# A change to a kernel

A Trainium2 kernel in raw Bass. Each change is traced through the code before it is run; then its result is given, and at the end why.

## The inputs

From the reference program:

~~~python
D_MODEL = 1024
BATCH = 1
SEQ = 512
DEPTH = 1
CHUNK = 64
QBLK = 128
A_QBLK = CHUNK
HEAD_DIM = 64
A_HEADS = 8
A_DIM = A_HEADS * HEAD_DIM
IDX_HEADS = 8
IDX_DIM = 64
TOPK_MAX = 256
B_HEADS = 8
B_DIM = B_HEADS * HEAD_DIM
C_HEADS = 4
C_HEAD_DIM = 128
C_DIM = C_HEADS * C_HEAD_DIM
N_MEM = 256
N_BRANCH = 3
D_FF = ((8 * D_MODEL // 3 + 255) // 256) * 256
REL_BUCKETS = 32
REL_MAX_DIST = 128
EPS = 1e-6
SPLIT_SIZES = (A_DIM, A_DIM, A_DIM, IDX_HEADS * IDX_DIM, IDX_DIM, IDX_HEADS,
               B_DIM, B_DIM, B_DIM, C_DIM, N_BRANCH * D_MODEL)
N_IN = sum(SPLIT_SIZES)
DEPTH_2 = 2
N_A = DEPTH_2 // 2
N_B = DEPTH_2 - N_A
PLE_DIM = 256
ROPE_THETA = 10000.0
A_HEADS_2 = 4
A_DQK = 128
A_DV = 256
A_QK = A_HEADS_2 * A_DQK
A_VW = A_HEADS_2 * A_DV
A_CONV = 4
A_CHUNK = 64
A_COLS = 2 * A_QK + 3 * A_VW + 2 * A_HEADS_2
B_KV_HEADS = 4
B_HD = 128
DILATED_GROUPS = ((128, 1), (512, 4), (2048, 16))
B_GROUPS = len(DILATED_GROUPS)
B_QW = B_GROUPS * B_KV_HEADS * B_HD
def setup_inputs(seed=0):
    out = dict(first_inputs(seed))
    for name, value in second_inputs(seed + 1).items():
        if name != "x":
            out[name + "_2"] = value
    return out
def setup_inputs(seed=0):
    import zlib
    import numpy as np
    out = dict(_drawn_inputs(seed))
    spreads = {}
    factors = {'b_gate': 8.0,
     'g_mem': 8.0,
     'g_mix_post': 3.319,
     'g_ffn_pre': 3.147,
     'g_ffn_post': 4.719,
     'hnorm_a_2': 3.598,
     'norm_kv_2': 8.0,
     'knorm_2': 8.0,
     'norm_b_2': 8.0,
     'qnorm_b_2': 8.0,
     'ple_norm_2': 7.307}
    for name, (base, spread) in spreads.items():
        noise = np.random.default_rng([zlib.crc32(name.encode()), seed]).standard_normal(out[name].shape)
        drawn = base * np.exp(spread * noise) if base else spread * noise
        out[name] = __import__('jax').numpy.asarray(drawn.astype(out[name].dtype))
    for name, factor in factors.items():
        out[name] = (out[name] * factor).astype(out[name].dtype)
    return out
~~~

## The kernel

This version passes the check below. Parts that the changes do not touch are left out, as marked.

~~~python
from contextlib import ExitStack
import math
import numpy as np
import concourse.bass as bass
from concourse import mybir
F32 = mybir.dt.float32
F32R = mybir.dt.float32r
ALU = mybir.AluOpType
ACT = mybir.ActivationFunctionType
AX_X = mybir.AxisListType.X
ds = bass.ds
P = 128
S = 512
NT = S // P
D = 1024
KD = D // P
SLAB = 2048
HALF = 512
# ... lines 19 to 30 left out
STAGES = [("mk", 2), ("mv", 2), ("cq", 2), ("ik", 1), ("iq", 2), ("aqk", 4), ("av", 2), ("bqk", 4),
# ... lines 32 to 37 left out
BASE, EV_A, EV_V, COUNT = {}, {}, {}, dict(STAGES)
# ... lines 39 to 41 left out
        BASE[name], EV_A[name], EV_V[name] = g, a, v
# ... lines 43 to 54 left out
NORMS = {n: i for i, n in enumerate(["mem", "x", "post", "ffn", "fpost", "a2", "g0", "kv3", "g1"])}
SQUARES = {"mem": 0, "x": 2, "post": 6, "ffn": 6, "fpost": 14, "a2": 14, "g0": 22, "kv3": 30, "g1": 38}
# ... lines 57 to 62 stand in the diff
        first = 2 * (BASE[SEAMS[name]] % 2)
# ... lines 64 to 66 left out
WIDE = {"v2": 2, "o2": 2, "z2": 2, "wout2": 2, "pg0": 2, "kv3": 2, "q3": 3, "wout3": 2, "pg1": 2}
# ... lines 68 to 101 left out
    dil = np.zeros((P, 4 * P), np.float32)
# ... lines 103 to 109 left out
LAG_T, LAG_OUT = 3, 4
# ... lines 111 to 113 left out
IK_W = 72
# ... lines 115 to 127 left out
def at(base, i, o, unroll=2):
    return base + o + unroll * i, (base + o) % 2, (base + o) // 2 + unroll // 2 * i
def over_slabs(eng, stage, body, first=0, count=None, unroll=2):
# ... lines 131 to 142 left out
def _program(nc, A, ctx):
    SB0 = 16512
    ARENA = 115
    def place(name, kib, words, dtype=F32, parts=P):
        return nc.alloc_sbuf_tensor_at(name, [parts, words], dtype, offset=SB0 + int(kib * 1024))
    def arena(name, kib, words, dtype=F32, parts=P):
        return place(name, ARENA + kib, words, dtype, parts)
    def sem(name):
        return ctx.enter_context(nc.semaphore(name))
# ... lines 152 to 156 left out
    h_hi = place("h_hi", 64, KD * S, F32R)
    h_lo = place("h_lo", 80, KD * S, F32R)
    sq = place("sq", 96, len(SQ) * P)
    dil = place("dil", 99.5, 4 * P)
# ... lines 161 to 164 left out
    def small(name, words):
        t = place(name, SMALL[0], words)
        SMALL[0] += -(-words * 4 // 32) * 32 / 1024
        assert SMALL[0] <= ARENA
        return t
# ... lines 170 to 180 left out
    em_col = small("em_col", 16)
    den = small("den", 16)
# ... lines 183 to 189 stand in the diff
    ROW = NT * D
# ... lines 191 to 205 left out
    yb_hi, yb_lo = arena("yb_hi", 16, 4 * S, F32R), arena("yb_lo", 24, 4 * S, F32R)
    bv = arena("bv", 64, NT * HALF)
# ... lines 208 to 216 left out
    bias = arena("bias", 66, 8 * S)
# ... lines 218 to 223 stand in the diff
    rows_out = arena("rows_out", 0, ROW)
    f_hi, f_lo = arena("f_hi", 0, NF * S, F32R), arena("f_lo", 44, NF * S, F32R)
    ff_sig, ff_prod = arena("ff_sig", 88, S), arena("ff_prod", 90, S)
    y_hi, y_lo = [ya_hi, yb_hi, yc_hi], [ya_lo, yb_lo, yc_lo]
# ... lines 228 to 244 left out
    k3, v3 = arena("k3", 40, NT * HALF), arena("v3", 32, NT * HALF)
    k3T, z3T = arena("k3T", 24, 4 * S), arena("z3T", 40, 4 * S)
    q3 = [arena(f"q3{g}", 48 + 8 * g, NT * HALF) for g in range(3)]
    q3T = arena("q3T", 0, 12 * S)
    rope_gc, rope_gs = arena("rope_gc", 72, NT * P), arena("rope_gs", 74, NT * P)
    rope_u = [arena("rope_u0", 76, HALF), arena("rope_u1", 82, HALF)]
# ... lines 251 to 256 stand in the diff
    far = [arena(f"far{a}", 86 + a, 2 * P) for a in range(4)]
    far_sum = arena("far_sum", 64, 16 * P)
    w_own, w_other, w_gap, w_factor = ([arena(f"{n}{x}", 90 + x + 0.125 * i, 32) for x in range(2)] for i, n in enumerate(("own", "other", "gap", "factor")))
# ... lines 260 to 263 left out
    banks = ctx.enter_context(nc.psum_tensor("banks", [P, 8, 512], F32))
    flat = banks[:].rearrange("p b n -> p (b n)")
    scratch = nc.dram_tensor("bias_scratch", (8, SPAN), F32, kind="Internal")
    row_scratch = nc.dram_tensor("row_scratch", (4, S), F32, kind="Internal")
    v_scratch = nc.dram_tensor("v_scratch", (S, HALF), F32, kind="Internal")
    near_scratch = [nc.dram_tensor(f"near_scratch{x}", (S, 4), F32, kind="Internal") for x in range(2)]
    far_scratch = [nc.dram_tensor(f"far_scratch{x}", (S, 4), F32, kind="Internal") for x in range(2)]
# ... lines 271 to 278 left out
    hi_made, lo_made, slab_used = sem("hi_made"), sem("lo_made"), sem("slab_used")
    ev_a, ev_v = sem("emptied_by_scalar"), sem("emptied_by_vector")
# ... lines 281 to 288 left out
    at_log, at_neg, at_exp, at_norm = sem("logits"), sem("logits_negated"), sem("exponents"), sem("probs")
    at_tr, at_trc, at_out, at_hi, at_lo = (sem(n) for n in ("probs_T", "probs_T_copied", "attn_out", "attn_hi", "attn_lo"))
    selected = sem("selected")
# ... lines 292 to 297 stand in the diff
    merge_step, ffn_step = sem("merge_step"), sem("ffn_step")
    lo_merged, lo_ffn, cv_mul = sem("merged_lo_made"), sem("ffn_lo_made"), sem("conv_first_silu")
# ... lines 300 to 305 left out
    rp_sq, rp_ms, rp_rs, rp_done, rp_T, rp_Tc = (sem(n) for n in (
        "rope_squares", "rope_ms", "rope_rs", "rope_done", "rope_T", "rope_T_copied"))
    v_out, v_in = sem("values_out"), sem("values_by_residue_in")
    k_turned = sem("keys_by_residue")
    dl_log, dl_min, dl_exp, dl_sum = (sem(n) for n in ("dilated_logits", "dilated_minima", "dilated_exps", "dilated_far_sums"))
    st_out, st_in = sem("statistics_out"), sem("statistics_in")
# ... lines 312 to 318 left out
    def slot_of(tensor, slot, words=SLAB):
        return tensor[:, slot * SLAB:slot * SLAB + words]
    def wait_tile(eng, stage, t, c=0):
# ... lines 322 to 332 left out
        return SQUARES[norm] + ((3, 4, 7, 8) if pre else (1, 2, 5, 6))[t]
# ... lines 334 to 340 stand in the diff
        at_ = 4 * (4 * far_unit + i) + 2 * s + h % 2
        return buf[x][:, at_:at_ + 1]
# ... lines 343 to 345 left out
    def logit_bank(pair):
        return 6 + pair % 2 if pair < 4 else pair % 4
# ... lines 348 to 353 left out
    def _(sp):
        first = slot_of(raw, 0).rearrange("p (k c) -> p k c", k=KD)
# ... lines 356 to 363 left out
        def load(stage, pieces, first=0, count=None, unroll=2):
            def body(i, s, j):
                g, slot, _ = at(BASE[stage], i, s, unroll)
                if BASE[stage] + s >= 2:
                    sp.wait_ge(lo_made, g - 1)
                for dst, src in pieces(slot, s, j):
                    sp.dma_start(dst, src).then_inc(slab_in[slot], 16)
            over_slabs(sp, stage, body, first, count, unroll)
        def columns(w, c0, rows=D, width=256):
            kt = rows // P
            def pieces(slot, s, j):
                dst = slot_of(raw, slot, kt * width).rearrange("p (k c) -> p k c", k=kt)
# ... lines 376 to 386 stand in the diff
                    sp.dma_start(dst[:, q:q + 2], w[row + q * P:row + (q + 2) * P, HALF * c:HALF * (c + 1)].rearrange("(k p) c -> p k c", p=P)
                                 ).then_inc(slab_in[g % 2], 16)
# ... lines 389 to 392 left out
        def index_pieces(slot, s, j):
            dst = slot_of(raw, slot, KD * IK_W).rearrange("p (k c) -> p k c", k=KD)
# ... lines 395 to 397 left out
        for row, v in ((40, A["norm_b_2"]), (48, A["ple_norm_2"][0]), (56, A["ple_norm_2"][1]), (V_BGATE, A["b_gate"])):
# ... lines 399 to 428 left out
        def gate_pieces(slot, s, j):
            dst = slot_of(raw, slot, KD * P).rearrange("p (k c) -> p k c", k=KD)
# ... lines 431 to 436 left out
        load_wide("z2", A["w_in_a_2"][:, 3072:4096])
        load_wide("wout2", A["w_out_a_2"])
# ... lines 439 to 448 stand in the diff
                sp.wait_ge(r_cols, 8 + 4 * c + t + 1)
                sp.dma_start(A["out"][t * P:(t + 1) * P, HALF * c:HALF * (c + 1)], R3[:, t, HALF * c:HALF * (c + 1)]).then_inc(out_done, 16)
        sp.wait_ge(out_done, 128)
    @block.gpsimd
    def _(pool):
# ... lines 454 to 469 left out
        def lo_quarter(g, quarter, piece_made=None):
            c = slice((g % 2) * SLAB + quarter * SLAB // 4, (g % 2) * SLAB + (quarter + 1) * SLAB // 4)
            if g < BASE["cq"] and quarter < 2:
                pool.wait_ge(first_half_hi, g + 1)
            else:
                pool.wait_ge(hi_made, g + 1)
            ins = pool.tensor_tensor(w_lo[:, c], raw[:, c], w_hi[:, c].bitcast(F32), ALU.subtract)
            if quarter == 3:
                ins.then_inc(lo_made, 1)
            elif piece_made is not None:
                ins.then_inc(piece_made, 1)
# ... lines 481 to 553 left out
        for quarter in range(4):
# ... lines 555 to 557 left out
        for quarter in range(4):
# ... lines 559 to 590 left out
        pool.wait_ge(rp_Tc, 4)
        for h in range(4):
            pool.tensor_copy(k3R[:, h * S:(h + 1) * S].rearrange("p (c j) -> p j c", c=4),
# ... lines 594 to 606 stand in the diff
        root("g1")
        split_lo(BASE["pp1"] + 1, SLABS)
    @block.tensor
    def _(pe):
        def mm(out, lhsT, rhs, start, stop, **kw):
            return pe.matmul(out, lhsT, rhs, start=start, stop=stop, **kw)
        def mm3(out, l_hi, l_lo, r_hi, r_lo, start, stop):
            mm(out, l_hi, r_hi, start, False)
            mm(out, l_hi, r_lo, False, False)
            return mm(out, l_lo, r_hi, False, stop)
# ... lines 617 to 638 left out
        def wait_slab(stage, i, s, j, unroll=2, whole=True):
            g, slot, _ = at(BASE[stage], i, s, unroll)
            for ev, table, share in ((ev_a, EV_A, 0), (ev_v, EV_V, 1)):
                if stage in WHOLE or SHARES.get(stage, (1, 1))[share] == 0:
                    pe.wait_ge(ev, table[stage])
                elif BASE[stage] + s >= 2:
                    pe.wait_ge(ev, table[stage] + j - 1)
            if whole:
                pe.wait_ge(lo_made, g + 1)
            return slot
# ... lines 649 to 664 left out
        def in_quarters(stage, s, ready=None):
# ... lines 666 to 674 left out
        def gemm_T(stage, x_hi, x_lo, kt=KD, tok=S, first=0, count=None, after=None, whole=True):
# ... lines 676 to 687 left out
        def gemm_wide(stage, c, x_hi, x_lo, half, kt=KD, ready=None, bank_free=None, between=None, after_tile=None):
# ... lines 689 to 711 left out
        def gemm_rows(stage, x_hi, x_lo, kt=KD, tok=S, width=256, first=0, count=None, after=None, between=None, whole=True, begun=0):
# ... lines 713 to 786 left out
        slot = wait_slab("ik", 0, 0, 0)
        hi, lo = (slot_of(w, slot, KD * IK_W).rearrange("p (k c) -> p k c", k=KD) for w in (w_hi, w_lo))
# ... lines 789 to 796 left out
        for step in range(16 + LAG_OUT):
# ... lines 798 to 864 left out
        for step in range(32 + LAG_OUT):
# ... lines 866 to 873 left out
                pair_outputs(step - LAG_OUT - 1)
# ... lines 875 to 894 stand in the diff
            rows = slice(64 * (h % 2), 64 * (h % 2) + 64)
# ... lines 896 to 899 left out
        def stick_sums(h, part, pairs):
            for jt, kt in pairs:
                off = (kt - jt) * P
                ins = mm(stick_tiles(h)[jt][:, off:], sums_r[:, 0:P] if jt == kt else sums_r[:, P:2 * P],
                         part[:, TILE_AT[kt]:TILE_AT[kt] + TILE_N[kt]], False, part is sp_lo and kt == NT - 1, skip_group_check=True)
# ... lines 905 to 916 stand in the diff
            pe.wait_ge(at_lo, 8)
            pe.wait_ge(ev_a, EV_A["bv"] + 1)
            pe.wait_ge(ev_v, EV_V["bv"] + 1)
            stick_z_mm(0, (1, 3, 2))
# ... lines 921 to 927 stand in the diff
                        pe.wait_ge(st_a, 2 * (step - 2) + n + 1)
                    stick_z_mm(step, tiles)
            if step == 3:
                pe.wait_ge(ev_a, EV_A["gate"])
                pe.wait_ge(ev_v, EV_V["gate"])
            if step >= 3 and step % 2 == 1:
                stick_pair((step - 3) // 2)
# ... lines 935 to 942 stand in the diff
                pe.wait_ge(st_sp, 2 * h + 1)
# ... lines 944 to 961 stand in the diff
                gate_slab(i, s)
        def gemm_whole(stage, x_hi, x_lo, ready=None, ahead_of_last=None):
# ... lines 964 to 1067 left out
        for step in range(1, 4 + 1):
# ... lines 1069 to 1116 left out
        def normalised_0():
            pe.wait_ge(ev_v, EV_V["kv3"] + 4)
# ... lines 1119 to 1123 left out
                  bank_free=lambda t: pe.wait_ge(t_lo, TR["kv3"] + t + 1), after_tile={(0, 2): columns_1})
# ... lines 1125 to 1131 stand in the diff
                    ins = pe.transpose(banks[:, 4 * half + h, t * P:(t + 1) * P], src[:, t * HALF + h * P:t * HALF + (h + 1) * P], const("ident"))
                ins.then_inc(rp_T, 1)
        def rope_copied(group):
            return lambda b: pe.wait_ge(rp_Tc, 4 * group + b + 1)
        def rows_of_p1():
            pe.wait_ge(ev_v, EV_V["q3"] + 8)
# ... lines 1138 to 1149 left out
        free = rope_copied(2)
        def z_steps(s, first, stop):
            g = BASE["z3"] + s
            hi, lo = (slot_of(w, g % 2).rearrange("p (k c) -> p k c", k=KD) for w in (w_hi, w_lo))
            for n in range(first, stop):
                b, k = divmod(n, KD)
                ins = mm3(banks[:, 4 + 2 * s + b, :], hi[:, k, b * P:(b + 1) * P], lo[:, k, b * P:(b + 1) * P],
                          h_hi[:, k * S:(k + 1) * S], h_lo[:, k * S:(k + 1) * S], k == 0, k == KD - 1)
            if stop == 2 * KD:
                ins.then_inc(slab_used, 1)
        def pair_of_logits(pair):
            bank = logit_bank(pair)
            for b in range(2):
                x, far_unit, h, i = unit_of(2 * pair + b)
                c0 = 256 * b
                if far_unit:
                    for w in (1, 2):
                        ins = mm(banks[:, bank, c0 + (w - 1) * P:c0 + w * P], q3T[:, (4 * w + h) * S + i * P:(4 * w + h) * S + (i + 1) * P],
                                 k3R[:, h * S + i * P:h * S + (i + 1) * P], True, True)
                else:
                    k0 = max(0, (i - 1) * P)
                    ins = mm(banks[:, bank, c0:c0 + (i + 1) * P - k0], q3T[:, h * S + i * P:h * S + (i + 1) * P],
                             k3T[:, h * S + k0:h * S + (i + 1) * P], True, True)
            ins.then_inc(dl_log, 1)
# ... lines 1174 to 1200 stand in the diff
            if group >= 2:
                pe.wait_ge(dp_copied, group - 1)
            bank = 4 + group % 2
# ... lines 1204 to 1246 left out
        for group in range(2, 6):
# ... lines 1248 to 1257 left out
        for group in range(8, 12):
# ... lines 1259 to 1269 left out
    def _(act):
# ... lines 1271 to 1278 left out
        def link(ins):
            links[0] += 1
            ins.then_inc(chain_a, 1)
            act.wait_ge(chain_a, links[0])
        def split_hi(i, stage, s, unroll=2):
            if BASE[stage] + s + 1 >= SLABS:
                return
            g, slot, turn = at(BASE[stage], i, s + 1, unroll)
            words = {BASE["ik"]: KD * IK_W, BASE["gt2"]: KD * P}.get(BASE[stage] + s + 1, SLAB)
            act.wait_ge(slab_in[slot], 32 * (turn + 1))
            if BASE[stage] + s + 1 >= 2:
                act.wait_ge(slab_used, g - 1)
            act.activation(slot_of(w_hi, slot, words), slot_of(raw, slot, words), ACT.Copy).then_inc(hi_made, 1)
        def each_slab(stage, empty, first=0, count=None, unroll=2, split_first=True):
# ... lines 1293 to 1304 left out
        def to_T(dst, tok=S, scale=1.0, shift=0):
# ... lines 1306 to 1308 left out
        def to_rows(dst, width, tiles=NT):
# ... lines 1310 to 1334 left out
        def split_group(stage, c, split_first=True):
# ... lines 1336 to 1351 left out
        def transposed_hi(name, tiles, gain, dst, tok=S, first=0):
# ... lines 1353 to 1361 left out
        def copy_probs(u, dst, n, tr=None):
# ... lines 1363 to 1437 left out
        for step in range(16 + LAG_OUT):
# ... lines 1439 to 1458 left out
        for step in range(32 + LAG_OUT):
# ... lines 1460 to 1476 left out
        for step in range(8 + 2):
            if step < 8:
# ... lines 1479 to 1485 left out
                    made.append(chained(act.activation(e[:, c], z[:, c], ACT.Abs)))
# ... lines 1487 to 1492 stand in the diff
                    act.activation(e[:, c], e[:, c], ACT.Ln, bias=1.0).then_inc(st_ln, 1)
                if 1 <= step <= 8:
                    h = step - 1
                    act.wait_ge(st_r, 2 * h + n + 1)
                    act.activation(stick_a[h % 4][:, c], flat[:, stick_at(h) + c.start:stick_at(h) + c.stop], ACT.Exp).then_inc(st_a, 1)
            if step == 0:
                act.wait_ge(slab_used, BASE["bv"] + 2)
# ... lines 1500 to 1502 left out
            if step >= 3 and step % 2 == 1:
                pair = (step - 3) // 2
# ... lines 1505 to 1526 stand in the diff
        def scaled_rows(norm, first):
            act.wait_ge(n_rs, PRE_ROOTS[norm])
            for t in range(first, NT):
                m = NT * NORMS[norm] + t
                act.activation(xs[:, t * D:(t + 1) * D], R3[:, t], ACT.Copy, scale=rstd[:, m:m + 1]).then_inc(n_xs_act, 1)
# ... lines 1532 to 1626 left out
        for step in range(4 + 2):
# ... lines 1628 to 1690 left out
        def rope_scale(group):
            src, emptied = (k3, EV_V["kv3"]) if group == 0 else (q3[group - 1], EV_V["q3"] + 4 * (group - 1))
            act.wait_ge(rp_rs, group + 1)
            for t in range(NT):
                act.wait_ge(ev_v, emptied + t + 1)
                for h in range(4):
                    x = src[:, t * HALF + h * P:t * HALF + (h + 1) * P]
                    ins = act.activation(x, x, ACT.Copy, scale=head_rs[:, 4 * t + h:4 * t + h + 1])
            ins.then_inc(rp_done, 1)
        def rope_copies(group):
# ... lines 1701 to 1728 stand in the diff
        def copy_turned(group):
            act.wait_ge(dp_tr, group + 1)
            if group >= 3:
                act.wait_ge(dp_pv, group - 2)
            n = (3 * P, 4 * P, 4 * P)[group % 3]
            act.activation(prob3T[group % 3][:, 0:n], banks[:, 4 + group % 2, 0:n], ACT.Copy).then_inc(dp_copied, 1)
# ... lines 1735 to 1743 left out
            wait_tile(act, "kv3", t, 1)
# ... lines 1745 to 1756 left out
        rope_scale(2)
# ... lines 1758 to 1794 stand in the diff
    @block.vector
    def _(dve):
        links = [0]
        def link(ins):
            links[0] += 1
            ins.then_inc(chain_v, 1)
            dve.wait_ge(chain_v, links[0])
        def each_slab(stage, empty, first=0, count=None):
            def body(i, s, j):
                g, slot, _ = at(BASE[stage], i, s)
# ... lines 1805 to 1807 left out
        def to_T(dst, tok=S, scale=1.0):
# ... lines 1809 to 1811 left out
        def to_rows(dst, width, tiles=NT):
# ... lines 1813 to 1840 left out
        def scaled_rows(norm, root_no, src, dst, tiles=NT):
# ... lines 1842 to 1851 left out
        def transposed_lo(name, tiles, gain, hi, lo, tok=S, first=0):
# ... lines 1853 to 1894 left out
        scale_c = 128.0 ** -0.5
# ... lines 1896 to 1917 left out
        for step in range(16 + LAG_OUT):
# ... lines 1919 to 1935 left out
        for step in (14, 15):
# ... lines 1937 to 1960 left out
        for n, (stage, s, empty) in enumerate(to_empty):
# ... lines 1962 to 1972 left out
        for step in range(32 + LAG_OUT):
# ... lines 1974 to 1990 left out
        for step in range(8 + 2):
            for n, c in enumerate((LATER, FIRST)) if step < 8 else ():
# ... lines 1993 to 2010 left out
                dve.tensor_tensor(sp_lo[:, c], sp_raw[:, c], sp_hi[:, c].bitcast(F32), ALU.subtract).then_inc(st_sl, 1)
            if step == 0:
                dve.wait_ge(slab_used, BASE["bv"] + 2)
                to_rows(bv, HALF)(0, 1, 1, (BASE["bv"] + 1) % 2)
# ... lines 2015 to 2039 stand in the diff
# ... lines 2040 to 2157 left out
        for step in range(4 + 2):
# ... lines 2159 to 2251 left out
        dve.wait_ge(ev_v, EV_V["kv3"] + 4)
        rope_tables(P)
        transposed_lo("b3", KD, V_GAIN["b3"], h_hi, h_lo)
        for t in (1, 3):
            wait_tile(dve, "kv3", t, 1)
            dve.tensor_scalar(v3[:, t * HALF:(t + 1) * HALF], banks[:, 4 + t, :], root_of("kv3", t), None, ALU.mult).then_inc(ev_v, 1)
        rope_rows(1)
# ... lines 2259 to 2270 stand in the diff
            dve.wait_ge(dl_log, u // 2 + 1)
            if far_unit:
# ... lines 2273 to 2283 stand in the diff
        def pairs_of(buf):
            return buf.rearrange("p (n h) -> p n h", h=2)
        def gaps(x):
            dve.wait_ge(st_in, 32 * (x + 1))
# ... lines 2288 to 2297 left out
        def scaled_probs(h):
            for t in range(NT):
                dve.tensor_scalar(near_at(h, t), near_at(h, t), share_at(h, 0, t), None, ALU.mult).then_inc(dp_norm, 1)
            dve.wait_ge(dl_sum, 4 * h + 4)
            for c in range(4):
                buf = far_sum[:, (4 * h + c) * P:(4 * h + c + 1) * P]
                dve.tensor_scalar(buf, buf, share_at(h, 1, c), None, ALU.mult).then_inc(dp_norm, 1)
        def head_result(h):
            y, hi, lo = prob_y[:], y3_hi[:, h * S:(h + 1) * S], y3_lo[:, h * S:(h + 1) * S]
            dve.wait_ge(dp_pv, 3 * h + 3)
            dve.wait_ge(at_lo, 8 + h)
            dve.tensor_tensor(y, banks[:, 6 + h % 2, :], z3T[:, h * S:(h + 1) * S], ALU.mult).then_inc(at_y, 1)
# ... lines 2310 to 2330 stand in the diff
        for h in (2, 3):
# ... lines 2332 to 2364 left out
~~~

## The check

Each version is built for the chip and then run in the instruction-level simulator with its race detector on. The run must end, and the outputs must be finite and agree with the reference within bounds. A version can fail by a data race, a semaphore race, a deadlock, NaN or inf, wrong values, a read of memory that it has not written, or a refusal by the build. The simulator fills memory that was never written with NaN and refuses most reads of bytes that still belong to an earlier tile.

## Change 1, to the kernel above

~~~diff
--- before.py
+++ after.py
@@ -57,6 +57,7 @@
 SCALED = {"x": 0, "ffnA": 4, "ffnB": 4, "a2A": 7, "a2B": 7, "g0": 10, "b3": 11, "g1": 15}
 SCALED_BY_ACT = {("ffnB", 3): 1, ("a2B", 3): 2, ("g0", 1): 3, ("g0", 2): 4, ("g0", 3): 5, ("g1", 1): 6, ("g1", 2): 7, ("g1", 3): 8}
 PRE_ROOTS = {"ffn": 9, "a2": 16, "g0": 17, "g1": 19}
+DILATED_ORDER = (1, 2, 0)
 SEAMS = {"ffnA": "ffn_in", "a2A": "gt2"}
 def transposed_bank(name, k):
     if name in SEAMS:
@@ -183,7 +184,7 @@
     den_inv = small("den_inv", 16)
     head_ss = small("head_ss", 16)
     head_ms = small("head_ms", 16)
-    head_rs = small("head_rs", 16)
+    head_rs, head_ns = small("head_rs", 16), small("head_ns", 16)
     top8 = small("top8", 24)
     def const(name):
         return sq[:, SQ[name] * P:(SQ[name] + 1) * P]
@@ -218,6 +219,7 @@
     offset = [arena(f"offset{a}", 53 + 2 * a, S) for a in range(2)]
     prob = [arena(f"prob{a}", 82 + 2 * a, S) for a in range(4)]
     probT = [place(f"probT{a}", 99.5 + 2 * a, S) for a in range(2)]
+    early_logits, early_up = (place(n, 99.5 + 2 * a, S) for a, n in enumerate(("early_logits", "early_up")))
     merged_hi, merged_lo = arena("merged_hi", 48, KD * S, F32R), arena("merged_lo", 64, KD * S, F32R)
     gate = [arena(f"gate{a}", 80 + 2 * a, S) for a in range(2)]
     term, summed = arena("term", 84, S), arena("summed", 86, S)
@@ -251,6 +253,7 @@
     rope_sq = arena("rope_sq", 84, NT * HALF)
     p_rows2 = arena("p_rows2", 78, NT * 256)
     pT2_hi, pT2_lo = arena("pT2_hi", 48, 2 * S, F32R), arena("pT2_lo", 52, 2 * S, F32R)
+    z3_sig = arena("z3_sigmoid", 8, 4 * S)
     k3R = place("k3_residues", 101.5, 4 * S)
     v3R = arena("v3_residues", 56, NT * HALF)
     near = [arena(f"near{h}", 72 + 3.5 * h, 7 * P) for h in range(4)]
@@ -292,6 +295,7 @@
     sums_made, st_sl = sem("sums_constants"), sem("stick_sp_lo")
     at_y = sem("attn_bank_read")
     mask_made, offset_made = sem("masks_made"), sem("offset_made")
+    early_gate_done, early_out = sem("early_gate_logits_done"), sem("early_gate_block_copied")
     st_z, st_ln, st_sp, st_r, st_a, st_am, st_pv, st_hi, st_lo = (sem(n) for n in (
         "stick_z", "stick_ln", "stick_sp", "stick_r", "stick_a", "stick_masked", "stick_pv", "stick_hi", "stick_lo"))
     cv, cv_sig = sem("conv_done"), sem("conv_sig")
@@ -334,7 +338,7 @@
     def near_at(h, t):
         return near[h][:, (2 * t - 1) * P if t else 0:(2 * t + 1) * P]
     def unit_of(u):
-        x, far_unit, n = u // 16, u % 16 // 8, u % 8
+        x, far_unit, n = u // 16, 1 - u % 16 // 8, u % 8
         return x, far_unit, 2 * x + n // 4, n % 4
     def stat_at(buf, u, s):
         x, far_unit, h, i = unit_of(u)
@@ -376,11 +380,11 @@
                 src = w[:, ds(c0 + width * j, width)].rearrange("(k p) c -> p k c", p=P)
                 return [(dst[:, q:q + kt // 2], src[:, q:q + kt // 2]) for q in (0, kt // 2)]
             return pieces
-        def load_wide(stage, w):
+        def load_wide(stage, w, order=(0, 1, 2)):
             per = COUNT[stage] // WIDE[stage]
             for s in range(COUNT[stage]):
                 g = BASE[stage] + s
-                c, row = s // per, s % per * HALF
+                c, row = order[s // per], s % per * HALF
                 dst = slot_of(raw, g % 2).rearrange("p (k c) -> p k c", k=4)
                 sp.wait_ge(lo_made, g - 1)
                 for q in (0, 2):
@@ -439,10 +443,25 @@
         load("pp0", full_rows(A["w_ple_2"][0]))
         load_wide("pg0", A["w_ple_gate_2"][0])
         load_wide("kv3", A["w_kv_2"])
-        load_wide("q3", A["w_in_b_2"][:, 0:3 * HALF])
+        load_wide("q3", A["w_in_b_2"][:, 0:3 * HALF], order=DILATED_ORDER)
+        sp.wait_ge(ev_a, EV_A["kv3"] + 2)
+        sp.wait_ge(ev_v, EV_V["kv3"] + 6)
+        sp.dma_start(v_scratch.ap().rearrange("(t p) f -> p t f", p=P), v3[:].rearrange("p (t f) -> p t f", t=NT)).then_inc(v_out, 16)
         load("z3", columns(A["w_in_b_2"], 3 * HALF))
+        sp.wait_ge(v_out, 16)
+        sp.wait_ge(rp_T, 12)
+        sp.dma_start(v3R[:], v_scratch.ap().rearrange("(j c) f -> j (c f)", c=4)).then_inc(v_in, 16)
         load_wide("wout3", A["w_out_b_2"])
+        def statistics(x):
+            sp.wait_ge(dl_exp, 16 * (x + 1))
+            sp.dma_start(near_scratch[x].ap().rearrange("(t p) w -> p t w", p=P), w_own[x][:, 0:16].rearrange("p (t w) -> p t w", t=NT)).then_inc(st_out, 16)
+            sp.dma_start(far_scratch[x].ap().rearrange("(j c) w -> j (c w)", c=4), w_own[x][:, 16:32]).then_inc(st_out, 16)
+            sp.wait_ge(st_out, 32 * (x + 1))
+            sp.dma_start(w_other[x][:, 0:16].rearrange("p (t w) -> p t w", t=NT), far_scratch[x].ap().rearrange("(t p) w -> p t w", p=P)).then_inc(st_in, 16)
+            sp.dma_start(w_other[x][:, 16:32], near_scratch[x].ap().rearrange("(j c) w -> j (c w)", c=4)).then_inc(st_in, 16)
+        statistics(0)
         load("pp1", full_rows(A["w_ple_2"][1]))
+        statistics(1)
         load_wide("pg1", A["w_ple_gate_2"][1])
         for c in range(2):
             for t in range(NT):
@@ -594,13 +613,15 @@
                              k3T[:, h * S:(h + 1) * S].rearrange("p (j c) -> p j c", c=4)).then_inc(k_turned, 1)
         split_lo(BASE["z3"], BASE["z3"] + 2)
         rope_root(3)
+        pool.wait_ge(rp_T, 16)
         for n in range(16):
-            u = 16 * (n // 8) + 8 + n % 8
+            u = 16 * (n // 8) + n % 8
             buf = far[n % 4]
             pool.wait_ge(dl_exp, u + 1)
             pool.tensor_tensor(far_sum[:, n * P:(n + 1) * P], buf[:, 0:P], buf[:, P:2 * P], ALU.add).then_inc(dl_sum, 1)
-            if n in (1, 3, 5, 7):
-                lo_quarter(BASE["wout3"], n // 2)
+            if n == 7:
+                for quarter in range(4):
+                    lo_quarter(BASE["wout3"], quarter)
         for quarter in range(4):
             lo_quarter(BASE["wout3"] + 1, quarter)
         split_lo(BASE["wout3"] + 2, BASE["pp1"] + 1)
@@ -875,20 +896,37 @@
             products_beside(BESIDE_A, step)
         def gate_weights(slot):
             return (slot_of(w, slot, 12 * P).rearrange("p (k c) -> p k c", k=12) for w in (w_hi, w_lo))
-        def gate_logits(slot, first, stop):
+        def gate_logits(slot, bank, first, stop):
             hi, lo = gate_weights(slot)
             for k in range(first, stop):
-                mm3(banks[:, 2 * slot, :], hi[:, k], lo[:, k], h_hi[:, k * S:(k + 1) * S], h_lo[:, k * S:(k + 1) * S], k == 0, k == KD - 1)
-        def gate_slab(i, s, up_free=None, begun=0):
+                ins = mm3(banks[:, bank, :], hi[:, k], lo[:, k], h_hi[:, k * S:(k + 1) * S], h_lo[:, k * S:(k + 1) * S], k == 0, k == KD - 1)
+            return ins
+        def gate_up(slot, bank, s, first, stop):
+            hi, lo = gate_weights(slot)
+            for k in range(first, stop):
+                ins = mm3(banks[:, bank, :], hi[:, KD + k], lo[:, KD + k], y_hi[s % 3][:, k * S:(k + 1) * S],
+                          y_lo[s % 3][:, k * S:(k + 1) * S], k == 0, k == 3)
+            return ins
+        def gate_slab(i, s):
             slot = wait_slab("gate", i, s, s + 6 * i, 6)
-            hi, lo = gate_weights(slot)
-            gate_logits(slot, begun, KD)
-            if up_free is not None:
-                up_free()
-            for k in range(4):
-                ins = mm3(banks[:, 2 * slot + 1, :], hi[:, KD + k], lo[:, KD + k], y_hi[s % 3][:, k * S:(k + 1) * S],
-                          y_lo[s % 3][:, k * S:(k + 1) * S], k == 0, k == 3)
-            ins.then_inc(slab_used, 1)
+            gate_logits(slot, 2 * slot, 0, KD)
+            gate_up(slot, 2 * slot + 1, s, 0, 4).then_inc(slab_used, 1)
+        EARLY = BASE["gate"] % 2
+        def early_products(first, stop):
+            for n in range(first, stop):
+                if n == 0:
+                    pe.wait_ge(lo_made, BASE["gate"] + 1)
+                    pe.wait_ge(ev_v, EV_V["gate"])
+                if n < KD:
+                    ins = gate_logits(EARLY, 1, n, n + 1)
+                    if n == KD - 1:
+                        ins.then_inc(early_gate_done, 1)
+                else:
+                    if n == KD:
+                        pe.wait_ge(early_out, 1)
+                    ins = gate_up(EARLY, 1, 0, n - KD, n - KD + 1)
+                    if n == KD + 3:
+                        ins.then_inc(slab_used, 1)
         def stick_tiles(h):
             return [flat[:, stick_at(h) + TILE_AT[kt]:stick_at(h) + TILE_AT[kt] + TILE_N[kt]] for kt in range(NT)]
         def stick_z_mm(h, tiles):
@@ -905,12 +943,12 @@
             return ins
         def stick_pair(p):
             pe.wait_ge(st_am, 2 * p + 2)
-            if p >= 2:
-                pe.wait_ge(st_lo, p - 1)
+            if p >= 1:
+                pe.wait_ge(st_lo, p)
             for kt in range(NT):
                 for b in range(2):
                     h = 2 * p + b
-                    ins = mm(banks[64 * b:64 * b + 64, p % 2, kt * P:], bv[:, kt * HALF + h * 64:kt * HALF + (h + 1) * 64],
+                    ins = mm(banks[64 * b:64 * b + 64, 0, kt * P:], bv[:, kt * HALF + h * 64:kt * HALF + (h + 1) * 64],
                              stick_a[h % 4][:, TILE_AT[kt]:TILE_AT[kt] + TILE_N[kt]], kt == 0, kt == NT - 1, skip_group_check=True)
             ins.then_inc(st_pv, 1)
         def first_stick_z():
@@ -921,7 +959,10 @@
             stick_z_mm(0, (0,))
         gemm_rows("bv", h_hi, h_lo, count=1, begun=KD)
         gemm_rows("bv", h_hi, h_lo, first=1, count=1, between=first_stick_z)
+        BEFORE_Z = {2: (2, 3), 3: (4, 5), 4: (6, 7), 6: (8, 9), 7: (10, 12)}
+        BEFORE_FIRST = {1: (0, 2), 2: (3, 4), 3: (5, 6), 4: (7, 8), 6: (9, 10)}
         for step in range(1, 8 + 2):
+            early_products(*BEFORE_Z.get(step, (0, 0)))
             if step < 8:
                 for n, tiles in enumerate(((1, 3, 2), (0,))):
                     if step >= 2:
@@ -935,8 +976,9 @@
             if step == 1:
                 pe.wait_ge(sums_made, 1)
             if step == 8:
-                pe.wait_ge(st_a, 14)
-                gate_logits(wait_slab("gate", 0, 0, 0, 6), 0, 2)
+                pe.wait_ge(early_out, 2)
+                pe.wait_ge(lo_made, BASE["gate"] + 2)
+                gate_logits(1 - EARLY, 1, 0, 3)
             if step <= 8:
                 h = step - 1
                 later = [(jt, kt) for kt in range(1, NT) for jt in range(1, kt + 1)]
@@ -944,18 +986,23 @@
                 stick_sums(h, sp_hi, later)
                 pe.wait_ge(st_sl, 2 * h + 1)
                 stick_sums(h, sp_lo, later).then_inc(st_r, 1)
+                early_products(*BEFORE_FIRST.get(step, (0, 0)))
                 if step == 8:
-                    gate_logits(BASE["gate"] % 2, 2, 3)
+                    gate_logits(1 - EARLY, 1, 3, 4)
                 first = [(0, kt) for kt in range(NT)]
                 pe.wait_ge(st_sp, 2 * h + 2)
                 stick_sums(h, sp_hi, first)
                 pe.wait_ge(st_sl, 2 * h + 2)
                 stick_sums(h, sp_lo, first).then_inc(st_r, 1)
             if step == 8:
-                gate_slab(0, 0, begun=3)
-        pe.wait_ge(st_lo, 3)
-        gate_slab(0, 1, lambda: pe.wait_ge(st_lo, 4))
-        for s in range(2, 6):
+                gate_logits(1 - EARLY, 1, 4, 6)
+        gate_logits(1 - EARLY, 1, 6, KD)
+        pe.wait_ge(st_lo, 4)
+        gate_up(1 - EARLY, 0, 1, 0, 4).then_inc(slab_used, 1)
+        pe.wait_ge(lo_made, BASE["gate"] + 3)
+        gate_logits(EARLY, 2 * EARLY, 0, KD)
+        gate_up(EARLY, 2 * EARLY + 1, 2, 0, 4).then_inc(slab_used, 1)
+        for s in range(3, 6):
             gate_slab(0, s)
         with pe.Fori(1, KD // 2) as i:
             for s in range(6):
@@ -1125,7 +1172,8 @@
         gemm_wide("kv3", 1, hk_hi, hk_lo, 1, between=normalised_0, after_tile={(1, 1): normalised_1})
         def rope_transposes(group):
             half = (group + 1) % 2
-            pe.wait_ge(rp_done, group + 1)
+            if group < 3:
+                pe.wait_ge(rp_done, group + 1)
             src = k3 if group == 0 else q3[group - 1]
             for h in range(4):
                 for t in range(NT):
@@ -1174,27 +1222,29 @@
         pe.wait_ge(lo_made, BASE["z3"] + 1)
         free(0)
         z_steps(0, 0, KD)
-        free(1)
-        z_steps(0, KD, 2 * KD)
-        for pair in range(4):
-            if pair < 2:
-                free(2 + pair)
-            else:
-                pe.wait_ge(dl_min, 2 * (pair - 2) + 2)
-            pair_of_logits(pair)
+        pe.wait_ge(rp_Tc, 12)
+        pe.wait_ge(k_turned, 4)
+        pair_of_logits(0)
+        pair_of_logits(1)
         pe.wait_ge(ev_v, EV_V["q3"] + 12)
         rope_transposes(3)
+        z_steps(0, KD, KD + 4)
+        for pair in (2, 3):
+            pe.wait_ge(dl_min, 2 * (pair - 2) + 2)
+            pair_of_logits(pair)
+        z_steps(0, KD + 4, 2 * KD)
         pe.wait_ge(lo_made, BASE["z3"] + 2)
-        pe.wait_ge(dl_min, 8)
-        z_steps(1, 0, 2)
-        pe.wait_ge(rp_Tc, 16)
-        pe.wait_ge(k_turned, 4)
+        free = rope_copied(3)
         for pair in range(4, 16):
-            if pair >= 8:
+            if pair < 8:
+                free(pair - 4)
+            else:
                 pe.wait_ge(dl_min, 2 * (pair - 4) + 2)
             pair_of_logits(pair)
             n = pair - 4
-            z_steps(1, 2 + n + min(n, 2), 3 + n + min(n + 1, 2))
+            if n == 0:
+                pe.wait_ge(dl_min, 8)
+            z_steps(1, n + min(n, 4), 1 + n + min(n + 1, 4))
         def turned(group):
             h, n = divmod(group, 3)
             pe.wait_ge(dp_norm, 8 * h + (2, 4, 8)[n])
@@ -1487,6 +1537,12 @@
                 for n, c in enumerate((LATER, FIRST)):
                     act.wait_ge(chain_a, made[n])
                     made[n] = chained(act.activation(e[:, c], e[:, c], ACT.Exp, scale=-1.0))
+            if step == 5:
+                act.wait_ge(early_gate_done, 1)
+                act.activation(early_logits[:], banks[:, 1, :], ACT.Copy).then_inc(early_out, 1)
+            if step == 7:
+                act.wait_ge(slab_used, BASE["gate"] + 1)
+                act.activation(early_up[:], banks[:, 1, :], ACT.Copy).then_inc(early_out, 1)
             for n, c in enumerate((LATER, FIRST)):
                 if step < 8:
                     act.wait_ge(chain_a, made[n])
@@ -1505,22 +1561,25 @@
                 if pair == 3:
                     split_hi(0, "gate", 1, 6)
                 act.wait_ge(st_pv, pair + 1)
-                act.activation(yb_hi[:, pair * S:(pair + 1) * S], banks[:, pair % 2, :], ACT.Copy).then_inc(st_hi, 1)
+                act.activation(yb_hi[:, pair * S:(pair + 1) * S], banks[:, 0, :], ACT.Copy).then_inc(st_hi, 1)
         act.wait_ge(st_r, 16)
         act.preload_act_table_set("sigmoid_and_others")
-        def gate_of(i, s, j, slot):
+        def gate_of(i, s, j, slot, logits=None):
             act.wait_ge(ev_v, EV_V["gate"] + j - 1)
             ft = 2 * i + s // 3
-            act.activation(gate[slot][:], banks[:, 2 * slot, :], ACT.Sigmoid,
+            act.activation(gate[slot][:], banks[:, 2 * slot, :] if logits is None else logits, ACT.Sigmoid,
                            bias=col[:, ds(V_BGATE + KD * (s % 3) + ft, 1)]).then_inc(ev_a, 1)
-        def gate_slab(i, s, split=True):
+        def gate_slab(i, s, split=True, logits=None):
             if split:
                 split_hi(i, "gate", s, 6)
             g, slot, _ = at(BASE["gate"], i, s, 6)
             act.wait_ge(slab_used, g + 1)
-            gate_of(i, s, s + 6 * i, slot)
-        for s in range(6):
-            gate_slab(0, s, s > 1)
+            gate_of(i, s, s + 6 * i, slot, logits)
+        act.wait_ge(early_out, 1)
+        gate_slab(0, 0, False, early_logits[:])
+        gate_slab(0, 1, False, banks[:, 1, :])
+        for s in range(2, 6):
+            gate_slab(0, s)
         with act.Fori(1, KD // 2) as i:
             for s in range(6):
                 gate_slab(i, s)
@@ -1701,28 +1760,21 @@
             half = (group + 1) % 2
             for h in range(4):
                 n = 4 * group + h
-                dst = k3T[:, h * S:(h + 1) * S] if group == 0 else q3T[:, (n - 4) * S:(n - 3) * S]
+                dst = k3T[:, h * S:(h + 1) * S] if group == 0 else q3T[:, (4 * DILATED_ORDER[group - 1] + h) * S:(4 * DILATED_ORDER[group - 1] + h + 1) * S]
                 src = banks[:, 4 * half + h, :]
-                if group >= 2:
+                if group in (1, 2):
                     dst, src = dst.rearrange("p (c j) -> p j c", c=4), src.rearrange("p (j c) -> p j c", c=4)
                 act.wait_ge(rp_T, n + 1)
                 act.activation(dst, src, ACT.Copy).then_inc(rp_Tc, 1)
-        def exp_of_z3(s):
-            act.wait_ge(slab_used, BASE["z3"] + s + 1)
-            act.activation(z3T[:, 2 * s * S:2 * (s + 1) * S], flat[:, 2048 + 1024 * s:3072 + 1024 * s], ACT.Exp, scale=-1.0).then_inc(ev_a, 1)
+        def sigmoid_of_z3(s):
+            act.wait_ge(ev_v, EV_V["z3"] + s + 1)
+            act.wait_ge(dl_log, 12)
+            act.activation(z3_sig[:, 2 * s * S:2 * (s + 1) * S], z3T[:, 2 * s * S:2 * (s + 1) * S], ACT.Sigmoid).then_inc(ev_a, 1)
         def exps_of(u):
             x, far_unit, h, i = unit_of(u)
             buf = far[far_unit_no(u) % 4][:] if far_unit else near_at(h, i)
             act.wait_ge(dl_min, u + 1)
             act.activation(buf, buf, ACT.Exp, bias=stat_at(w_own, u, 0), scale=-1.0, accum_out=stat_at(w_own, u, 1)).then_inc(dl_exp, 1)
-        def statistics_out(x):
-            act.wait_ge(dl_exp, 16 * (x + 1))
-            act.dma_start(near_scratch[x].ap().rearrange("(t p) w -> p t w", p=P), w_own[x][:, 0:16].rearrange("p (t w) -> p t w", t=NT)).then_inc(st_out, 16)
-            act.dma_start(far_scratch[x].ap().rearrange("(j c) w -> j (c w)", c=4), w_own[x][:, 16:32]).then_inc(st_out, 16)
-        def statistics_in(x):
-            act.wait_ge(st_out, 32 * (x + 1))
-            act.dma_start(w_other[x][:, 0:16].rearrange("p (t w) -> p t w", t=NT), far_scratch[x].ap().rearrange("(t p) w -> p t w", p=P)).then_inc(st_in, 16)
-            act.dma_start(w_other[x][:, 16:32], near_scratch[x].ap().rearrange("(j c) w -> j (c w)", c=4)).then_inc(st_in, 16)
         def factors(x):
             act.wait_ge(dl_gap, x + 1)
             act.activation(w_factor[x][:], w_gap[x][:], ACT.Exp).then_inc(dl_factor, 1)
@@ -1758,37 +1810,24 @@
         split_hi(0, "q3", 5)
         transposed_hi("p1", 2, None, pT2_hi)
         rope_squares(3)
-        act.wait_ge(ev_a, EV_A["kv3"] + 2)
-        act.wait_ge(ev_v, EV_V["kv3"] + 6)
-        act.dma_start(v_scratch.ap().rearrange("(t p) f -> p t f", p=P), v3[:].rearrange("p (t f) -> p t f", t=NT)).then_inc(v_out, 16)
         rope_copies(2)
         split_hi(0, "z3", 0)
-        rope_scale(3)
-        act.wait_ge(v_out, 16)
-        act.dma_start(v3R[:], v_scratch.ap().rearrange("(j c) f -> j (c f)", c=4)).then_inc(v_in, 16)
         for u in range(4):
             exps_of(u)
         rope_copies(3)
-        for u in range(4, 8):
+        for u in range(4, 32):
             exps_of(u)
-        exp_of_z3(0)
-        split_hi(0, "z3", 1)
-        for u in range(8, 16):
-            exps_of(u)
-        statistics_out(0)
-        for u in range(16, 32):
-            exps_of(u)
-            if u == 18:
-                statistics_in(0)
+            if u == 11:
+                split_hi(0, "z3", 1)
             if u == 27:
                 factors(0)
-        statistics_out(1)
-        exp_of_z3(1)
+        sigmoid_of_z3(0)
+        copy_turned(0)
+        copy_turned(1)
+        sigmoid_of_z3(1)
         split_hi(0, "wout3", 0)
-        for group in range(12):
+        for group in range(2, 12):
             copy_turned(group)
-            if group == 2:
-                statistics_in(1)
             if group == 5:
                 factors(1)
         gated_addition("wout3", "g1", "pg1", "pp1", 8, None)
@@ -2015,25 +2054,32 @@
             if step >= 3 and step % 2 == 1:
                 pair = (step - 3) // 2
                 dve.wait_ge(st_hi, pair + 1)
-                dve.tensor_tensor(yb_lo[:, pair * S:(pair + 1) * S], banks[:, pair % 2, :], yb_hi[:, pair * S:(pair + 1) * S].bitcast(F32),
+                dve.tensor_tensor(yb_lo[:, pair * S:(pair + 1) * S], banks[:, 0, :], yb_hi[:, pair * S:(pair + 1) * S].bitcast(F32),
                                   ALU.subtract).then_inc(st_lo, 1)
-        with dve.Fori(0, KD // 2) as i:
+        def gated(i, s, up=None):
+            g, slot, _ = at(BASE["gate"], i, s, 6)
+            j, ft, branch = s + 6 * i, 2 * i + s // 3, s % 3
+            dve.wait_ge(ev_a, EV_A["gate"] + j + 1)
+            dst = summed if branch == 0 else term
+            dve.tensor_tensor(dst[:], gate[slot][:], banks[:, 2 * slot + 1, :] if up is None else up, ALU.mult).then_inc(ev_v, 1)
+            dve.wait_ge(ev_v, EV_V["gate"] + j + 1)
+            if branch:
+                dve.tensor_tensor(summed[:], summed[:], term[:], ALU.add).then_inc(merge_step, 1)
+                dve.wait_ge(merge_step, 3 * ft + branch)
+            if branch == 2:
+                hi, lo = merged_hi[:, ds(ft * S, S)], merged_lo[:, ds(ft * S, S)]
+                dve.tensor_copy(hi, summed[:]).then_inc(merge_step, 1)
+                dve.wait_ge(merge_step, 3 * ft + 3)
+                dve.tensor_tensor(lo, summed[:], hi.bitcast(F32), ALU.subtract).then_inc(lo_merged, 1)
+                dve.wait_ge(lo_merged, ft + 1)
+        dve.wait_ge(early_out, 2)
+        gated(0, 0, early_up[:])
+        gated(0, 1, banks[:, 0, :])
+        for s in range(2, 6):
+            gated(0, s)
+        with dve.Fori(1, KD // 2) as i:
             for s in range(6):
-                g, slot, _ = at(BASE["gate"], i, s, 6)
-                j, ft, branch = s + 6 * i, 2 * i + s // 3, s % 3
-                dve.wait_ge(ev_a, EV_A["gate"] + j + 1)
-                dst = summed if branch == 0 else term
-                dve.tensor_tensor(dst[:], gate[slot][:], banks[:, 2 * slot + 1, :], ALU.mult).then_inc(ev_v, 1)
-                dve.wait_ge(ev_v, EV_V["gate"] + j + 1)
-                if branch:
-                    dve.tensor_tensor(summed[:], summed[:], term[:], ALU.add).then_inc(merge_step, 1)
-                    dve.wait_ge(merge_step, 3 * ft + branch)
-                if branch == 2:
-                    hi, lo = merged_hi[:, ds(ft * S, S)], merged_lo[:, ds(ft * S, S)]
-                    dve.tensor_copy(hi, summed[:]).then_inc(merge_step, 1)
-                    dve.wait_ge(merge_step, 3 * ft + 3)
-                    dve.tensor_tensor(lo, summed[:], hi.bitcast(F32), ALU.subtract).then_inc(lo_merged, 1)
-                    dve.wait_ge(lo_merged, ft + 1)
+                gated(i, s)
         def projection(stage, post, pre, gains_loaded, tiles_before, name):
             dve.wait_ge(ld_gain, gains_loaded)
             rows_before = 3 * (stage == "ffn_out")
@@ -2259,12 +2305,14 @@
         rope_rows(2)
         transposed_lo("p1", 2, None, pT2_hi, pT2_lo)
         rope_rows(3)
+        def raw_z3(s):
+            dve.wait_ge(slab_used, BASE["z3"] + s + 1)
+            dve.tensor_copy(z3T[:, 2 * s * S:2 * (s + 1) * S], flat[:, 2048 + 1024 * s:3072 + 1024 * s]).then_inc(ev_v, 1)
         def silu_of_z3(s):
-            part = z3T[:, 2 * s * S:2 * (s + 1) * S]
+            part = slice(2 * s * S, 2 * (s + 1) * S)
+            dve.wait_ge(ev_v, EV_V["z3"] + s + 1)
             dve.wait_ge(ev_a, EV_A["z3"] + s + 1)
-            link(dve.tensor_scalar(part, part, 1.0, None, ALU.add))
-            link(dve.reciprocal(part, part))
-            dve.tensor_tensor(part, flat[:, 2048 + 1024 * s:3072 + 1024 * s], part, ALU.mult).then_inc(ev_v, 1)
+            link(dve.tensor_tensor(z3T[:, part], z3T[:, part], z3_sig[:, part], ALU.mult))
         def least(u):
             x, far_unit, h, i = unit_of(u)
             n = 2 * P if far_unit or i else P
@@ -2273,11 +2321,11 @@
                 m = far_unit_no(u)
                 if m >= 4:
                     dve.wait_ge(dl_sum, m - 3)
-                buf, mask = far[m % 4][:], dil[:, 2 * P:4 * P]
+                buf, mask, factor = far[m % 4][:], dil[:, 2 * P:4 * P], -scale_c
             else:
-                buf, mask = near_at(h, i), dil[:, 2 * P - n:2 * P]
+                buf, mask, factor = near_at(h, i), dil[:, 2 * P - n:2 * P], head_ns[:, 4 * i + h:4 * i + h + 1]
             c0 = 256 * (u % 2)
-            dve.tensor_tensor_reduce(out=buf, in0=banks[:, logit_bank(u // 2), c0:c0 + n], in1=mask, scale=-scale_c, scalar=3.0e38,
+            dve.tensor_tensor_reduce(out=buf, in0=banks[:, logit_bank(u // 2), c0:c0 + n], in1=mask, scale=factor, scalar=3.0e38,
                                      op0=ALU.add, op1=ALU.min, accum_out=stat_at(w_own, u, 0)).then_inc(dl_min, 1)
         def of_kind(buf, s):
             return buf[:].rearrange("p (n s h) -> p n s h", s=2, h=2)[:, :, s, :]
@@ -2310,21 +2358,25 @@
             dve.wait_ge(at_y, h + 1)
             link(dve.tensor_copy(hi, y))
             dve.tensor_tensor(lo, y, hi.bitcast(F32), ALU.subtract).then_inc(at_lo, 1)
-        for u in range(16):
+        for u in range(8):
             least(u)
-        silu_of_z3(0)
-        for u in range(16, 24):
+        raw_z3(0)
+        dve.wait_ge(rp_rs, 4)
+        link(dve.tensor_scalar(head_ns[:, 0:16], head_rs[:, 0:16], -scale_c, None, ALU.mult))
+        for u in range(8, 26):
             least(u)
         gaps(0)
-        for u in range(24, 32):
+        for u in range(26, 32):
             least(u)
         shares(0)
         scaled_probs(0)
+        raw_z3(1)
+        scaled_probs(1)
+        silu_of_z3(0)
+        head_result(0)
         silu_of_z3(1)
-        scaled_probs(1)
-        head_result(0)
+        head_result(1)
         gaps(1)
-        head_result(1)
         shares(1)
         for h in (2, 3):
             scaled_probs(h)
~~~

### Trace

1. The hunks in order.
 - Constants: DILATED_ORDER = (1, 2, 0).
 - SBUF: `head_ns` (16 words), `early_logits` and `early_up` at 99.5 and 101.5, `z3_sig` at arena 8. Semaphores: `early_gate_done`, `early_out`.
 - `unit_of`: far units become the first eight of each sixteen.
 - SP: ordered q3 load; the value and statistics DMAs move here from ScalarE.
 - Pool: `rp_T` 16 wait, new unit numbers, one whole lo split at n == 7.
 - PE: gate slab 0 spread over the stick steps in bank 1, stick pairs in bank 0 only, slab 1 in banks 1 and 0; logits and z3 reordered.
 - ScalarE: two early copies, gate operands, sigmoid of z3, no `rope_scale(3)`.
 - VectorE: `gated` unrolled for i = 0, near factor from `head_ns`, raw z3 copy, new order.

2. Are all twelve early products issued, once and in order? Step 1 gives (0,2); step 2 gives 2 and 3; step 3 gives 4 and 5; step 4 gives 6 and 7; step 6 gives 8 and 9; step 7 gives (10,12). So n = 0..11 once each. n = 7 raises `early_gate_done`; n = 11 raises `slab_used` to BASE["gate"]+1.

3. Can those waits form a cycle? ScalarE step 5 waits `early_gate_done`, raised by PE step 4 before its "first" sums. PE step 4 needs logarithms that ScalarE made in step 3. PE n = 8, in step 6, waits `early_out` 1, from step 5. ScalarE step 7 waits `slab_used`, raised before PE issues z of step 7. PE step 8 waits `early_out` 2, which needs no sum of head 7. No cycle on these edges. PE also waits `lo_made` gate+1 in step 1 and gate+2 in step 8, earlier than before. Pool's splits there are left out, so their position against the masks is not visible. ScalarE makes hi of gate+2 at pair 3, after `slab_used` gate+1; that closes.

4. Bank 1: n = 0 overwrites what the bv slab left there. PE waits `ev_v` for gate but not `ev_a` until step 3. Does ScalarE empty part of bank 1? Which half each engine empties is in left-out bodies; gate uses 2*slot and 2*slot+1, and the wait fits VectorE owning the odd bank. Later uses are explicit: up starts after `early_out` 1, slab 1 logits after `early_out` 2. The Trainium skill's PSUM page says a group's first matmul clears bits over its own bank and quadrants; bank 1 never holds two open groups.

5. Bank 0: `if p >= 1: pe.wait_ge(st_lo, p)`. Pair 1 (step 5) needs `st_lo` 1, which VectorE raises in step 3; pair 3 (step 9) needs 3, from step 7. `gate_up(1 - EARLY, 0, ...)` waits `st_lo` 4. Closed.

6. The old `st_a` 14 wait is removed; do slab 2's banks still hold stick values? Slab 2 follows `st_lo` 4, which follows `st_hi` 4, `st_pv` 4 and `st_am` 8. Masking head 7 follows its exponents, so all stick reads are over. Slab 3 calls `wait_slab` with j = 3, hence ev_a and ev_v at gate+2: bank 1's sigmoid and bank 0's product are done.

7. Gate counters: ScalarE j = 0 waits its own copy, j = 1 waits `slab_used` gate+2. VectorE waits `early_out` 2, then ev_a gate+1, gate+2 and so on; one ev_v each. The loop starts at i = 1 with the same formulas. `gate[slot]` is written only after pair 3's `st_pv` 4. `early_logits` shares bytes with `dil` and probT. PE's probT reads precede `early_gate_done`, as matmuls complete in program order by the skill's TensorE page. The DMA that fills `dil` is left out; it must follow the gate's first sigmoid, and nothing printed settles it.

8. q3 order: columns arrive as groups 1, 2, 0. `rope_copies` writes group 1 to index 4..7, group 2 to 8..11, group 3 to 0..3; only groups 1 and 2 are permuted. Far logits read w = 1, 2 and near reads index h, so values match.

9. Group 3 is no longer scaled. Near units use `head_ns[:, 4*i+h]` = head_rs * -scale_c, made after `rp_rs` 4 and linked before `least(8)`. Logit rows are query rows of tile i, so the factor is per partition. The sum with the mask is multiplied by it, as the old constant was. It is a [P,1] fp32 pointer scalar, a form the VectorE page describes. Whether the builder accepts it as `scale` is not printed.

10. Logit banks. Pairs 0, 1 go to banks 6, 7 after `rp_Tc` 12, and `k_turned` 4 gives k3R. Group 3 transposes use banks 0..3 after ev_v q3+12. Pairs 2, 3 wait `dl_min` 2 and 4. Pair 4 waits rp_Tc 13, pair 7 waits 16: the bank is copied and the head it reads is present. z_steps(1) uses 6, 7 after `dl_min` 8. Its ranges run 0-2, 2-4, 4-6, 6-8, 8-9, ..., 15-16, complete.

11. far_sum at 64..72 covers q3[2]; Pool waits `rp_T` 16. v3R at 56..64 covers q3[1]; SP waits `rp_T` 12. z3_sig at 8..16 covers q3T group 1; ScalarE waits `dl_log` 12, and pair 11 is the last far pair. Placement of y3 and prob3T is left out.

12. SP cycle suspicion: does statistics(0) stand behind wout3 loads that need ScalarE past `factors(0)`? HALF input rows give wout3 two slabs, and Pool's `split_lo(BASE["wout3"] + 2, BASE["pp1"] + 1)` agrees. They wait lo_made z3+1 and z3+2, both before unit work. statistics(0) then needs `dl_exp` 16, which ScalarE raises after `dl_min` 16, and VectorE reaches that before gaps(0) at 26. pp1 waits lo_made wout3+1, from n == 7, whose hi split comes after u == 11; that split waits slab_used z3+1, issued before pair 4. Open. The second round's increments cannot fill `st_in` 32, since dl_exp 32 needs gaps(0) first.

13. Far buffers: least(4) waits dl_sum 1; Pool n = 0 needs `rp_T` 16, issued before pair 2. Unit 19 waits dl_sum 8, raised before Pool stops for the lo split. No cycle.

14. z3: `raw_z3(1)` empties banks 6, 7 with ev_v. silu waits its own ev_v and ev_a and links. ScalarE takes turned 0 and 1, then sigmoid 1, then turned 2. Head 0 needs turned 2, and `raw_z3(1)`, for which sigmoid 1 waits, comes before head 0, so no cycle. gaps(1) follows head 1, and ScalarE copies turned 5 before `factors(1)`.

15. No printed line shows a fault. The riskiest new access is slab 2's write to bank 2 without the `st_a` wait, closed by `pe.wait_ge(st_lo, 4)`. What remains rests on left-out lines, among them the dil load and Pool's gate splits, and on whether the builder accepts the AP as `scale`. The forecast is a pass.

Verdict before the run: it passes the check (chance of passing: 73 in 100).

### Result

The version passed the check. It also gave the right result on a Trainium2 chip.

## Why change 1 passed

A near version failed with a data race:

~~~text
RaceCondition: Single-core race (core 0)
WRITE(far_sum_196) without proper synchronization with prior op READ(q32_175) which is PE instruction #6618, but this WRITE is only synchronized with PE instructions through #6613.
Prior Instruction I-7527 :  PE Matmult wait:S[emptied_by_vector]>=116 out=[dt.float32@banks_set:[[4096, 128], [1, 128]]] in=[dt.float32@sq_55_set:[[768, 128], [1, 128]], dt.float32@q32_175_set:[[2048, 128], [1, 128]]] start_tensor_calc=True stop_tensor_calc=True is_transpose=True tile_size=(128, 128) tile_position=(0, 0) 
[cut]
~~~

From that version to this one:

~~~diff
--- before.py
+++ after.py
@@ -614,4 +614,5 @@
         split_lo(BASE["z3"], BASE["z3"] + 2)
         rope_root(3)
+        pool.wait_ge(rp_T, 16)
         for n in range(16):
             u = 16 * (n // 8) + n % 8
~~~

The most exposed place is the reuse of `q3[2]`. `far_sum` sits at arena 64 and spans 16*P words, 8 KiB, exactly the bytes of `q3[2]`, whose last readers are the transposes of `rope_transposes(3)`.

With `1 - u % 16 // 8`, far units come first. Pool's first sum needs `dl_exp` 1, hence `dl_min` 1 and `dl_log` 1. Pair 0 raises `dl_log`, and PE issues it before `rope_transposes(3)`, so that chain orders nothing against those transposes.

`pool.wait_ge(rp_T, 16)` does. Each head raises `rp_T` once, so 16 is the last head of the fourth group, and all reads of `q3[2]` are over.

The near version lacks only this line. Its message names the pair: WRITE(far_sum_196) against READ(q32_175), PE instruction #6618, with the write synchronized only through #6613. The prior instruction is a transpose.

Before the change, Pool's first sum needed unit 8. That unit belongs to pair 4, issued after `pe.wait_ge(rp_Tc, 16)`, which protected the same bytes.

The rule comes from the code and the message: a semaphore must order a write to reused bytes after their last read on another engine. The architecture page agrees that engines meet only through semaphores.

The trace in hindsight. The forecast was right. Step 11 closed the deciding risk: "far_sum at 64..72 covers q3[2]; Pool waits `rp_T` 16". Step 13 also showed that this wait makes no cycle, since `rope_transposes(3)` is issued before pair 2.



Step 15 ranked slab 2's bank write as riskiest, while the near version broke at step 11's line. "Bank 2" there needs an odd BASE["gate"], which the printed lines do not fully give.

Steps 3, 4, 6, 7, 9, 11 and 12 rested partly on left-out lines. The pass settles, for this build and its runs, the `dil` load, Pool's gate splits, bank 1's emptying and the operand given as `scale`. The chip result was right as well.

To carry over. When work units are reordered, find for each buffer laid over another's bytes which wait used to imply the last read, and check that the first write's waits, directly or through a chain, still imply that read.
